# A change to a kernel

A Trainium2 kernel in raw Bass. Each change is traced through the code before it is run; then its result is given, and at the end why.

## The inputs

From the reference program:

~~~python
D_MODEL = 1024
BATCH = 1
SEQ = 256
DEPTH = 2
DEC_BATCH = 1
DEC_SEQ = 256
PAST_LEN = 128
GLA_HEADS = 4
GLA_DK = 64
GLA_DV = 128
GLA_KW = GLA_HEADS * GLA_DK
GLA_WIDTH = GLA_HEADS * GLA_DV
GLA_GATE_RANK = 16
GLA_GATE_TEMP = 16.0
GLA_CHUNK = 64
HY_WIDTH = D_MODEL - GLA_WIDTH
HY_ORDER = 2
HY_DIRS = 2
HY_SHORT = 3
HY_BANDS = 8
HY_EMB = 1 + 2 * HY_BANDS
HY_FFN = 64
HY_N_FILT = HY_ORDER * HY_DIRS * HY_WIDTH
HY_FAST_DECAY = 0.3
HY_SLOW_DECAY = 1.5
HY_DECAY_TARGET = 1e-2
D_FF = -(-8 * D_MODEL // (3 * 256)) * 256
NORM_EPS = 1e-6
IN_SIZES = (GLA_KW, GLA_KW, GLA_WIDTH, GLA_WIDTH, 2 * GLA_GATE_RANK, (HY_ORDER + 1) * HY_WIDTH)
IN_WIDTH = sum(IN_SIZES)
kernel_name = "hybrid_gla_hyena_encoder"
_drawn_inputs = setup_inputs
def setup_inputs(seed: int = 0) -> dict:
    key = jax.random.key(seed)
    keys = jax.random.split(key, 26)
    def nrm(i, shape, scale):
        return scale * jax.random.normal(keys[i], shape, jnp.float32)
    L = DEPTH
    return {
        'x_prompt': nrm(0, (BATCH, SEQ, D_MODEL), 1.0),
        'x_sample': nrm(1, (DEC_BATCH, DEC_SEQ, D_MODEL), 1.0),
        'norm_mix': 1.0 + nrm(2, (L, D_MODEL), 0.02),
        'w_in': nrm(3, (L, D_MODEL, IN_WIDTH), D_MODEL ** -0.5),
        'gla_wg_f': nrm(4, (L, GLA_GATE_RANK, GLA_KW), GLA_GATE_RANK ** -0.5),
        'gla_bg_f': nrm(5, (L, GLA_KW), 0.1),
        'gla_wg_b': nrm(6, (L, GLA_GATE_RANK, GLA_KW), GLA_GATE_RANK ** -0.5),
        'gla_bg_b': nrm(7, (L, GLA_KW), 0.1),
        'gla_norm': 1.0 + nrm(8, (L, GLA_DV), 0.02),
        'hy_conv_w': nrm(9, (L, HY_SHORT, (HY_ORDER + 1) * HY_WIDTH), 0.5),
        'hy_conv_b': nrm(10, (L, (HY_ORDER + 1) * HY_WIDTH), 0.02),
        'hy_w1': nrm(11, (L, HY_EMB, HY_FFN), HY_EMB ** -0.5),
        'hy_b1': nrm(12, (L, HY_FFN), 0.1),
        'hy_freq1': 1.0 + nrm(13, (L, HY_FFN), 0.02),
        'hy_w2': nrm(14, (L, HY_FFN, HY_FFN), HY_FFN ** -0.5),
        'hy_b2': nrm(15, (L, HY_FFN), 0.1),
        'hy_freq2': 1.0 + nrm(16, (L, HY_FFN), 0.02),
        'hy_w3': nrm(17, (L, HY_FFN, HY_N_FILT), 0.01),
        'hy_skip': nrm(18, (L, HY_ORDER, HY_WIDTH), 0.1),
        'hy_norm': 1.0 + nrm(19, (L, HY_WIDTH), 0.02),
        'w_out': nrm(20, (L, D_MODEL, D_MODEL), D_MODEL ** -0.5),
        'norm_ffn': 1.0 + nrm(21, (L, D_MODEL), 0.02),
        'w_gate': nrm(22, (L, D_MODEL, D_FF), D_MODEL ** -0.5),
        'w_up': nrm(23, (L, D_MODEL, D_FF), D_MODEL ** -0.5),
        'w_down': nrm(24, (L, D_FF, D_MODEL), D_FF ** -0.5),
        'norm_final': 1.0 + nrm(25, (D_MODEL,), 0.02),
    }
def setup_inputs(seed=0):
    import zlib
    import numpy as np
    out = dict(_drawn_inputs(seed))
    spreads = {}
    factors = {'gla_bg_f': 3.488,
     'gla_bg_b': 3.5,
     'gla_norm': 5.228,
     'hy_freq1': 3.156,
     'hy_freq2': 2.682,
     'hy_norm': 2.991,
     'norm_ffn': 2.913,
     'norm_final': 2.812}
    for name, (base, spread) in spreads.items():
        noise = np.random.default_rng([zlib.crc32(name.encode()), seed]).standard_normal(out[name].shape)
        drawn = base * np.exp(spread * noise) if base else spread * noise
        out[name] = jnp.asarray(drawn.astype(out[name].dtype))
    for name, factor in factors.items():
        out[name] = (out[name] * factor).astype(out[name].dtype)
    return out
~~~

## The kernel

This version passes the check below. Parts that the changes do not touch are left out, as marked.

~~~python
import math
from contextlib import ExitStack
import numpy as np
import concourse.bass as bass
from concourse import mybir
F32 = mybir.dt.float32
F32R = mybir.dt.float32r
U8 = mybir.dt.uint8
ALU = mybir.AluOpType
ACT = mybir.ActivationFunctionType
P = 128
D_MODEL, SEQ, NSEQ, DEPTH = 1024, 256, 2, 2
TOK = SEQ * NSEQ
HEADS, DK, DV, RANK, TEMP = 4, 64, 128, 16, 16.0
HY, ORDERS = 512, 2
EMB, FFN_HY = 17, 64
D_FF = 2816
EPS = 1e-6
KT = D_MODEL // P
FT = D_FF // P
# ... lines 21 to 24 left out
U_OUT = 25
U_DOWN = U_OUT + KT
UNITS = U_DOWN + FT
# ... lines 28 to 40 left out
LEVELS = (128, 64, 32, 16, 8, 4, 2, 1)
MASKED = (16, 8, 4, 2, 1)
BLOCK = 64
NEAR = 2 * MASKED[0]
STEPS = ((0,), (1, 2), (3, 4, 5), (6, 7))
STEP_OF = (0, 1, 1, 2, 2, 2, 3, 3)
PUTS = (0, 0, 0, 3)
FACT = 6
# ... lines 49 to 61 left out
C_CW = 0
# ... lines 63 to 70 left out
C_Z = C_F2 + 1
C_MISC = C_Z + P
C_W3 = C_MISC + ORDERS * HY
C_W1 = C_W3 + ORDERS * HY
C_W2 = C_W1 + FFN_HY
N_PAR = C_W2 + P
SKIP_ROW = 64
K_ID = 0
K_FEAT = K_ID + P + P // 2
K_DFT = K_FEAT + SEQ
K_INV = K_DFT + 2 * 2 * P
K_WIN = K_INV + 4 * P
N_CST = K_WIN + 2 * HY
COMPS = 4
F_NET1, F_NET2 = 5, 8
F_HALVES = {12 + n: (n // 4, n // 2 % 2, n % 2) for n in range(8)}
SPARE = 5
OPENING = (("m1", 0), ("m2", 0), ("m1", 1), ("m2", 1), ("m1", 2), ("m2", 2), ("m6", 0), ("m6", 1), ("m5", 0), ("m7", 0),
           ("m7", 1), ("m4", 0), ("m3", 0), ("m4", 1), ("m5", 1), ("m6", 2), ("m3", 1))
EARLY = 2
ITEMS = OPENING + tuple((m, p + d) for p in range(EARLY, FT)
                        for m, d in (("m6", 0), ("m5", 0), ("m7", 0), ("m1", 1), ("m2", 1), ("m4", 0), ("m3", 0))
                        if p + d < FT and (m, p + d) != OPENING[-2])
LAST = FT - 1
CLOSING = (("m6", LAST), ("m3", LAST - 1), ("m7", LAST), ("m5", LAST), ("m4", LAST), ("m3", LAST))
ITEMS = ITEMS[:-len(CLOSING)] + CLOSING
N_ITEMS = len(ITEMS)
# ... lines 98 to 103 stand in the diff
REST_RANK = [sum(rest_on_vector(i) == rest_on_vector(j) for i in range(j + 1)) for j in range(N_ITEMS)]
N_VECTOR = sum(rest_on_vector(j) for j in range(N_ITEMS))
def raw_room(p):
    return "spec" if p == 1 else "u" if p == 0 or p % 2 else "ring"
# ... lines 108 to 113 left out
def chain_bank(p):
    return (2, 3, 5)[p] if p < 3 else 2 + (p + 1) % 2
def chain_before(p):
    return None if p < 3 else p - 3 if p < 5 else p - 2
def fourth_bank(p):
    return 7 if p and p % 2 == 0 else 4
# ... lines 120 to 132 left out
class Signal:
    def __init__(self, sem, per_layer):
        self.sem, self.per_layer = sem, per_layer
    def at(self, L, n):
        return L * self.per_layer + n
class Steps:
    def __init__(self, sem):
        self.sem, self.n = sem, 0
    def next(self):
        self.n += 1
        return self.n
def build(nc, x_d, units_d, pairs_d, par_d, cst_d, mask_d, gain_d, y_d):
    with ExitStack() as ctx:
        base = (nc.sbuf_base + 63) // 64 * 64
        place = [base]
        def sb(name, cols, dt=F32, at=None):
            size = cols * (1 if dt == U8 else 4)
            off = at
            if at is None:
                off = place[0]
                place[0] += (size + 31) // 32 * 32
            return nc.alloc_sbuf_tensor_at(name, [P, cols], dt, offset=off)
# ... lines 155 to 162 stand in the diff
        cst = sb("cst", N_CST)
        mask = sb("mask", len(MASKED) * NEAR, U8)[:, :].rearrange("p (l c) -> p l c", l=len(MASKED))
        par = sb("par", N_PAR)
        xs_at = place[0]
        xs = sb("xs", 2 * D_MODEL)[:, :].rearrange("p (r d) -> p r d", r=2)
        gain_at = place[0]
# ... lines 169 to 176 left out
        silu = sb("silu", 3 * SEQ, at=xs_at)[:, :].rearrange("p (r t) -> p r t", r=3)
        u2 = sb("u2", 2 * SEQ, at=xs_at + 12 * SEQ)[:, :].rearrange("p (r t) -> p r t", r=2)
# ... lines 179 to 192 left out
        vt_at = place[0]
# ... lines 194 to 199 left out
        spec = sb("spec", (COMPS + 2) * HY)[:, :].rearrange("p (f c) -> p f c", f=COMPS + 2)
        query_at = place[0]
        query = (sb("query0", TOK)[:, :], sb("query1", TOK, at=gain_at + 4 * SEQ)[:, :])
        sel = sb("sel", 2)
        sign = sb("sign", 1)
        hid_n = sb("hid_n", SEQ, at=spec_at + 16 * HY)
        assert place[0] <= nc.sbuf_usable_end, (place[0], nc.sbuf_usable_end)
        net_at = u_at + 8 * 4 * TOK
        high_at = net_at - 4 * FT * TOK
        assert mix + 4 * FT * TOK <= high_at and high_at == vt_at - 8 * TOK
        hid_rooms = sb("hid", FT * TOK, at=mix)[:, :].rearrange("p (f t) -> p f t", f=FT)
        lo_rooms = sb("hid_lo", FT * TOK, F32R, at=mix)[:, :].rearrange("p (f t) -> p f t", f=FT)
# ... lines 212 to 230 stand in the diff
            return 18 + f if f < 4 else f - 2 if f < 20 else f - 20
        ab = [t.rearrange("p (t k) c -> p t k c", t=2) for t in (spec[:, 0:COMPS], u[:, 8:12])]
        arg = sb("arg", SEQ, at=net_at)
        turn = sb("turn", SEQ, at=net_at + 4 * SEQ)
        hid1 = sb("hid1", SEQ, at=net_at + 8 * SEQ)
        hid_a = sb("hid_a", SEQ, at=gain_at)
# ... lines 237 to 250 left out
        feat = cst[0:EMB, K_FEAT:K_FEAT + SEQ]
# ... lines 252 to 255 left out
        win = cst[:, K_WIN:N_CST].rearrange("p (t c) -> p t c", t=2)
        ps = ctx.enter_context(nc.psum_tensor("ps", [P, 8, TOK], F32))
# ... lines 258 to 267 left out
        def item_raw(j):
            m, p = ITEMS[j]
            raw = raws[raw_room(p)]
            if m in SUMS and p >= EARLY:
                return ps[:, {"m5": 0, "m7": 1, "m6": 6, "m4": 0}[m], :]
# ... lines 273 to 280 stand in the diff
            return ps[:, OUT_BANKS[tt][n], :].rearrange("p (k t) -> p k t", k=4)
        def net_bank(L, n):
            return 6 + n if L == 0 else SPARE
# ... lines 284 to 290 left out
        s_par, s_gain = sem("s_par"), sem("s_gain")
# ... lines 292 to 301 left out
        xsd = Signal(sem("s_xsd"), 2 * TT)
# ... lines 303 to 315 left out
        prod_done = Signal(sem("s_prod_done"), N_ITEMS)
# ... lines 317 to 320 left out
        m1c = Signal(sem("s_m1c"), FT)
        u2c = Signal(sem("s_u2c"), FT)
        u3c = Signal(sem("s_u3c"), FT)
        gate1 = Signal(sem("s_gate1"), FT)
        silu1 = Signal(sem("s_silu1"), FT)
        silu2 = Signal(sem("s_silu2"), FT)
        up1 = Signal(sem("s_up1"), FT)
# ... lines 328 to 333 stand in the diff
        sqd = Signal(sem("s_sqd"), 2)
# ... lines 335 to 350 left out
        net = Signal(sem("s_net"), 2)
        turned = Signal(sem("s_turned"), 2)
        sine = Signal(sem("s_sine"), 2)
# ... lines 354 to 360 stand in the diff
        zp = Signal(sem("s_zp"), 4)
# ... lines 362 to 398 left out
        pls = Steps(sem("s_pls"))
# ... lines 400 to 422 left out
        def _(sp):
# ... lines 424 to 465 left out
            for L in range(DEPTH):
                for n in range(UNITS):
# ... lines 468 to 481 left out
                    if n == U_OUT - 3:
                        sp.wait_ge(xsd.sem, xsd.at(2 * L + 1, 0))
# ... lines 484 to 491 stand in the diff
            for tt in range(TT):
                if tt == TT - 1:
                    sp.wait_ge(xsd.sem, xsd.at(2 * DEPTH, 2 * tt + 1))
                    sp.dma_start(y_d[tt][:, half(0)], x[:, tt, half(0)]).then_inc(s_y, 16)
                    sp.wait_ge(s_fin, 1)
                    sp.dma_start(y_d[tt][:, half(1)], x[:, tt, half(1)]).then_inc(s_y, 16)
# ... lines 498 to 502 left out
        def _(act):
# ... lines 504 to 559 left out
            def x_round_keep(L, tt):
                for n in range(2):
# ... lines 562 to 564 left out
                    nc.scalar.activation(keep[:, 4 * n:4 * n + 4, tok(tt)], bank, ACT.Copy).then_inc(fhi.sem, 1)
            def last_rows_hi(L, tt):
                act.wait_ge(xt.sem, xt.at(2 * L + 1, 2 * tt + 2))
                nc.scalar.activation(h_hi[:, 4:8, tok(tt)], ps[:, OUT_BANKS[tt][1], :].rearrange("p (k t) -> p k t", k=4),
                                     ACT.Copy).then_inc(shi.sem, 1)
            def sum_round(L, dst, src, done):
# ... lines 571 to 587 stand in the diff
            def copy_up(L, p):
                act.wait_ge(s_half[raw_room(p), 0], half_value(L, p))
# ... lines 590 to 592 left out
                else:
                    act.wait_ge(item_lo_v.sem, item_lo_v.at(L, REST_RANK[NUMBER["m7", p - 1]]))
                nc.scalar.activation(ps[:, 1, :], raws[raw_room(p)][:, 1], ACT.Copy).then_inc(upc.sem, 1)
# ... lines 596 to 602 stand in the diff
                b = 2 * L + 1
# ... lines 604 to 653 left out
            def hid_round(L, f):
                if f < 4:
                    act.wait_ge(hid1d.sem, hid1d.at(L, f + 1))
                    act.wait_ge(hid2d.sem, hid2d.at(L, f + 1))
                    act.wait_ge(slo_p.sem, slo_p.at(L, 4))
# ... lines 659 to 664 stand in the diff
                nc.scalar.activation(oss[:, 0:1], ones[:, 0:1], ACT.Sqrt)
# ... lines 666 to 692 left out
            def round_tile(L, n):
                act.wait_ge(normed.sem, normed.at(L, n + 1))
                dst, src = (mg_hi[:, n], silu_r[:, n]) if n < HEADS else (mh_hi[:, n - HEADS], u[:, 8 + n - HEADS])
# ... lines 696 to 704 stand in the diff
                    if n % COMPS < 2:
                        act.wait_ge(kfp.sem, kfp.at(L, n + 1))
                        nc.scalar.activation(kf[:, n // COMPS, n % 2], ps[:, 6 + n % 2, :], ACT.Copy)\
# ... lines 708 to 829 left out
            for L in range(DEPTH):
# ... lines 831 to 918 left out
                for p in range(EARLY, FT):
                    if p == LAST:
# ... lines 921 to 932 stand in the diff
                    copy_u3(L, p)
                    for m in ("m5", "m7") if p + 1 < LAST else ("m7", "m5"):
                        hi_item(L, NUMBER[m, p + 1])
                    copy_m1(L, p + 1)
                    if L + 1 < DEPTH and p == F_NET1 + 2:
                        sine_of(L + 1, 0, hid1, FFN_HY)
                    if L + 1 < DEPTH and p == F_NET2 + 2:
                        sine_of(L + 1, 1, hid_a, P)
                    if p + 2 < FT:
                        hi_item(L, NUMBER["m1", p + 2])
                        copy_up(L, p + 2)
# ... lines 944 to 950 stand in the diff
                    hi_unit(L * UNITS + U_DOWN + f + 2)
# ... lines 952 to 956 left out
                else:
# ... lines 958 to 962 left out
                    nc.scalar.activation(x[:, TT - 1, half(1)], xs[:, 0, half(1)], ACT.Copy,
                                         scale=rs[:, TT - 1:TT]).then_inc(s_fin, 1)
        @block.gpsimd
        def _(pool):
# ... lines 967 to 976 left out
            def sum_rest(L, tt, done, lo, raw, hi, first):
                pool.wait_ge(shi.sem, shi.at(L, done))
                own = slice(P * (tt - 2), P * (tt - 2) + P)
                to = slice(P * (tt - 2 + first), P * (tt - 2 + first) + P)
                nc.gpsimd.tensor_tensor(lo[:, :, to], raw[:, :, own], hi[:, :, to].bitcast(F32),
                                        ALU.subtract).then_inc(slo_p.sem, 1)
            def reduce_rest(L, n, rows):
# ... lines 984 to 992 left out
                for c in TURN_PARTS:
                    a = pls.next()
                    nc.gpsimd.tensor_scalar(hid_b[0:rows, :], k, c, None, ALU.mult).then_inc(pls.sem, 1)
                    pool.wait_ge(pls.sem, a)
                    a = pls.next()
# ... lines 998 to 1012 stand in the diff
                                        hi_rooms[:, hi_room(f)].bitcast(F32), ALU.subtract).then_inc(hlo.sem, 1)
            def rest_tile(L, n):
                pool.wait_ge(ahi.sem, ahi.at(L, n + 1))
                if n < HEADS:
                    lo, src, hi = mg_lo[:, n], silu_r[:, n], mg_hi[:, n]
                else:
                    lo, src, hi = mh_lo[:, n - HEADS], u[:, 8 + n - HEADS], mh_hi[:, n - HEADS]
# ... lines 1020 to 1045 left out
            for L in range(DEPTH):
# ... lines 1047 to 1067 left out
                sum_rest(L, 2, 4, h_lo[:, 0:4], s3_raw, h_hi[:, 0:4], 2)
                sum_rest(L, 3, 6, h_lo[:, 0:4], s3_raw, h_hi[:, 0:4], 2)
                lo_item(L, 10)
                lo_item(L, 11)
# ... lines 1072 to 1080 stand in the diff
                        if p == F_NET1 + 1:
# ... lines 1082 to 1090 stand in the diff
                    if f + 4 < FT:
                        hid_rest(L, f + 4)
            pool.wait_ge(s_gain, 16 * (2 * DEPTH + 1))
            pool.wait_ge(xres.sem, xres.at(2 * DEPTH - 1, 2 * TT))
            nc.gpsimd.tensor_tensor(xs[:, 0, half(1)], x[:, TT - 1, half(1)], gain[:, half(1)], ALU.mult).then_inc(s_xg, 1)
        @block.vector
        def _(v):
# ... lines 1098 to 1150 left out
            def outer_sums(L, p):
# ... lines 1152 to 1158 left out
                    v.wait_ge(item_lo_v.sem, item_lo_v.at(L, REST_RANK[NUMBER["m4", p - 1]]))
# ... lines 1160 to 1163 left out
                nc.vector.tensor_tensor(ps[:, 1, :], raw[:, 2], ps[:, 1, :], ALU.subtract).then_inc(t13.sem, 1)
                nc.vector.tensor_tensor(ps[:, 6, :], raw[:, 2], ps[:, 0, :], ALU.subtract).then_inc(t2.sem, 1)
            def fourth_sum(L, p):
                v.wait_ge(item_lo_v.sem, item_lo_v.at(L, REST_RANK[NUMBER["m5", p]]))
# ... lines 1168 to 1183 stand in the diff
                    .then_inc(hid1d.sem, 1)
# ... lines 1185 to 1192 stand in the diff
                v.wait_ge(shi.sem, shi.at(L, 1 if tt == 2 else 3))
                nc.vector.tensor_tensor(s3_raw[:, :, own], keep[:, 0:4, own], rows_of(tt, 0), ALU.subtract).then_inc(ssum.sem, 1)
                v.wait_ge(ssum.sem, ssum.at(L, done + 1))
                nc.vector.tensor_tensor(rows_of(tt, 0), rows_of(tt, 1), s3_raw[:, :, own], ALU.subtract).then_inc(ssum.sem, 1)
# ... lines 1197 to 1278 left out
            def reduce_turn(L, n, rows, bank, b, f):
# ... lines 1280 to 1295 left out
                for c in TURN_PARTS:
                    a = dve.next()
                    nc.vector.scalar_tensor_tensor(out=t, in0=k, scalar=-c, in1=t, op0=ALU.mult,
                                                   op1=ALU.add).then_inc(dve.sem, 1)
                    v.wait_ge(dve.sem, a)
# ... lines 1301 to 1307 stand in the diff
                nc.vector.memset(hid_a[FFN_HY:P, 0:1], 0.0).then_inc(hidab.sem, 1)
            def window(L, o, t):
                bank = w3_bank(L, 2 * t)
                v.wait_ge(abp.sem, abp.at(L, 2 * o + t + 1))
                nc.vector.tensor_tensor(ab[o][:, t], ps[:, bank:bank + 2, :],
                                        win[:, t].unsqueeze(1).to_broadcast([P, 2, HY]), ALU.mult).then_inc(abr.sem, 1)
# ... lines 1314 to 1326 stand in the diff
                    v.wait_ge(zabs.sem, zabs.at(L, h + 1))
                    nc.vector.tensor_scalar(zneg[:, h], ps[:, 2 + h, :], par[:, C_BG + h:C_BG + h + 1], 0.0,
                                            ALU.add, ALU.min).then_inc(zmin.sem, 1)
                nc.vector.memset(bt.rearrange("p h (s t) -> p (h s) t", s=NSEQ)[DK:P, :, 0:1], 0.0)
            def evacuate(L, t):
# ... lines 1332 to 1334 left out
                scale, fwd, bwd = (DK ** -0.5, g2, g1) if kind == "q" else (1.0, g1, g2)
                for n in range(2):
                    h = 2 * i + n
                    rows = slice(DK * n, DK * n + DK)
# ... lines 1339 to 1341 left out
            def gate_sums(L, h):
                v.wait_ge(zln.sem, zln.at(L, h + 1))
                v.wait_ge(zmin.sem, zmin.at(L, h + 1))
                for s in range(NSEQ):
                    cols = slice(SEQ * s, SEQ * s + SEQ)
# ... lines 1347 to 1452 left out
            for L in range(DEPTH):
# ... lines 1454 to 1532 left out
                norm_ffn(L)
# ... lines 1534 to 1539 stand in the diff
                            arg_of(L + 1, 0, FFN_HY, C_B1, C_F1)
                        if p == F_NET2 + 1:
                            arg_of(L + 1, 1, P, C_B2, C_F2)
                        if p == F_NET2 + 3:
# ... lines 1544 to 1550 left out
                    if p + 1 < LAST:
                        lo_item(L, NUMBER["m5", p + 1])
                        fourth_sum(L, p + 1)
                        lo_item(L, NUMBER["m7", p + 1])
                    elif p + 1 == LAST:
                        lo_item(L, NUMBER["m7", p + 1])
                        lo_item(L, NUMBER["m5", p + 1])
# ... lines 1558 to 1565 stand in the diff
                    norm_final(2 * L + 2)
        @block.tensor
        def _(pe):
            def passes(out, g, k, act_hi, act_lo, start, stop):
                hi, lo = (w_tile(g, part)[:, P * k:P * k + P] for part in range(2))
# ... lines 1571 to 1573 left out
            def rows(banks, g, act_hi, act_lo, start, stop, fresh=False):
                hi, lo = w_tile(g, 0), w_tile(g, 1)
# ... lines 1576 to 1614 left out
                    nc.tensor.matmul(ps[:, 4, 0:P], ident, ident, start=True, stop=True)
            def net_one(L):
# ... lines 1617 to 1627 stand in the diff
                if t:
                    pe.wait_ge(abr.sem, abr.at(L, 2 * o + 1))
                elif o:
# ... lines 1631 to 1641 left out
            def filter_half(L, p, o, t, n):
                if n:
                    pe.wait_ge(wayr.sem, wayr.at(L - 1, 2 * o + t + 1))
                elif o or t:
                    pe.wait_ge(abr.sem, abr.at(L, 2 * o + t))
# ... lines 1647 to 1657 stand in the diff
                pe.wait_ge(rest_sem(j).sem, rest_sem(j).at(L, REST_RANK[j]))
# ... lines 1659 to 1675 stand in the diff
                        pe.wait_ge(slo_p.sem, slo_p.at(L, 2))
                    pe.wait_ge(u2c.sem, u2c.at(L, p + 1))
                    out, start = chain(p), False
                elif m == "m4":
# ... lines 1680 to 1689 left out
                else:
                    if p == 0:
                        pe.wait_ge(slo_p.sem, slo_p.at(L, 4))
                    pe.wait_ge(up2d.sem, up2d.at(L, p + 1))
                    out, start = fourth(p), False
# ... lines 1695 to 1704 stand in the diff
                for n in range(a, b):
# ... lines 1706 to 1712 stand in the diff
                    elif o:
                        pe.wait_ge(kfs.sem, kfs.at(L, o))
                    nc.tensor.matmul(ps[:, 6 + n % 2, :], dft[:, n % 2, e], ab[o][:, e, n % 2], start=True, stop=True)\
                        .then_inc(kfp.sem, 1)
            def low_rank_gates(L):
                for h in range(HEADS):
                    if h == 0:
                        pe.wait_ge(glrt.sem, glrt.at(L, 1))
                    rows = slice(2 * RANK * h, 2 * RANK * h + 2 * RANK)
# ... lines 1722 to 1895 left out
            for L in range(DEPTH):
# ... lines 1897 to 1956 left out
                for j in range(2, N_ITEMS):
                    product(L, j)
# ... lines 1959 to 1969 stand in the diff
                    g = L * UNITS + U_DOWN + f
                    pe.wait_ge(hlo.sem, hlo.at(L, f + 1))
                    for tt in range(TT):
                        if f == 0 and tt == 0 and L + 1 < DEPTH:
                            pe.wait_ge(abr.sem, abr.at(L + 1, 4))
# ... lines 1975 to 1982 left out
                for tt in range(TT):
                    if L + 1 == DEPTH and tt == TT - 1:
                        for n in range(2):
                            out = ps[:, DOWN_BANKS[tt][n], :]
                            for f in range(FT - GROUP, FT):
                                hi, lo = (w_tile(L * UNITS + U_DOWN + f, part)[:, half(n)] for part in range(2))
# ... lines 1989 to 2026 left out
    win = np.exp(-pos[:, None] * deltas).reshape(P, -1)
# ... lines 2028 to 2043 left out
    cols = [np.tile(w_in[:, 1536:1568], (1, 4)) if kind == "glr" else w_in[:, first[kind] + P * i:first[kind] + P * i + P]
            for kind, i in KINDS]
    return np.concatenate([
        tiles(np.concatenate(cols, axis=1)), a["w_out"][L].reshape(KT, P, D_MODEL), a["w_down"][L].reshape(FT, P, D_MODEL),
    ])
def pack_pairs(a, L):
    gate, up = (a[k][L].reshape(2, KT // 2, P, FT, P).transpose(3, 0, 2, 1, 4).reshape(FT, 2, P, -1) for k in ("w_gate", "w_up"))
    return np.stack([np.concatenate([gate[:, 0], up[:, 0]], axis=-1), np.concatenate([up[:, 1], gate[:, 1]], axis=-1)], axis=1)
def pack_par(a, L):
    par = np.zeros((P, N_PAR), np.float32)
# ... lines 2054 to 2068 left out
        rows = slice(FFN_HY * d, FFN_HY * (d + 1))
        par[rows, C_B2] = a["hy_b2"][L]
        par[rows, C_F2] = a["hy_freq2"][L]
# ... lines 2072 to 2074 left out
    for row in (0, SKIP_ROW):
# ... lines 2076 to 2101 left out
~~~

## The check

Each version is built for the chip and then run in the instruction-level simulator with its race detector on. The run must end, and the outputs must be finite and agree with the reference within bounds. A version can fail by a data race, a semaphore race, a deadlock, NaN or inf, wrong values, a read of memory that it has not written, or a refusal by the build. The simulator fills memory that was never written with NaN and refuses most reads of bytes that still belong to an earlier tile.

## Change 1, to the kernel above

~~~diff
--- before.py
+++ after.py
@@ -98,6 +98,9 @@
 NUMBER = {item: j for j, item in enumerate(ITEMS)}
 ASIDE_ITEMS = 4
 SUMS = ("m5", "m6", "m7", "m4")
+WIDE = 4
+def wide(m, p):
+    return p >= WIDE and m in ("m1", "m6", "m7", "m4")
 def rest_on_vector(j):
     m, p = ITEMS[j]
     return j < ASIDE_ITEMS or (m in SUMS and p >= EARLY)
@@ -155,8 +158,8 @@
         def sem(name):
             return ctx.enter_context(nc.semaphore(name))
         x = sb("x", TT * D_MODEL)[:, :].rearrange("p (t d) -> p t d", t=TT)
-        h_hi = sb("h_hi", KT * TOK, F32R)[:, :].rearrange("p (k t) -> p k t", k=KT)
-        h_lo = sb("h_lo", KT * TOK, F32R)[:, :].rearrange("p (k t) -> p k t", k=KT)
+        h_parts = sb("h_parts", 2 * KT * TOK, F32R)[:, :].rearrange("p (v k t) -> p v k t", v=2, k=KT)
+        h_hi, h_lo = h_parts[:, 0], h_parts[:, 1]
         w_raw = sb("w_raw", RAW * 1024)[:, :].rearrange("p (r c) -> p r c", r=RAW)
         w_hi = sb("w_hi", RING * 1024, F32R)[:, :].rearrange("p (r c) -> p r c", r=RING)
         w_lo = sb("w_lo", RING * 1024, F32R)[:, :].rearrange("p (r c) -> p r c", r=RING)
@@ -212,19 +215,22 @@
         hi_rooms = sb("hid_hi", FT * TOK, F32R, at=high_at)[:, :].rearrange("p (f t) -> p f t", f=FT)
         m1_of = sb("m1_of", 3 * SEQ, at=high_at)[:, :].rearrange("p (r t) -> p r t", r=3)
         up2 = sb("up2", 2 * SEQ, at=query_at)[:, :].rearrange("p (r t) -> p r t", r=2)
+        m1w = sb("m1w", 2 * TOK, at=high_at)[:, :].rearrange("p (r t) -> p r t", r=2)
+        u2w = sb("u2w", 2 * TOK, at=xs_at + 12 * SEQ)[:, :].rearrange("p (r t) -> p r t", r=2)
+        u3w = (sb("u3w0", TOK, at=gain_at + 8 * SEQ)[:, :], sb("u3w1", TOK, at=query_at)[:, :])
+        hid_m = sb("hid_m", SEQ, at=xs_at + 28 * SEQ)
         s_raw_at = mix + 8 * 4 * TOK
         s3_raw = sb("s3_raw", 4 * SEQ, at=s_raw_at)[:, :].rearrange("p (k t) -> p k t", k=4)
-        sum_hi = sb("sum_hi", 3 * 4 * SEQ, F32R, at=vt_at)[:, :].rearrange("p (n k t) -> p n k t", n=3, k=4)
-        sum_lo = sb("sum_lo", 3 * 4 * SEQ, F32R, at=vt_at + 48 * SEQ)[:, :].rearrange("p (n k t) -> p n k t", n=3, k=4)
+        sum_parts = sb("sum_parts", 24 * SEQ, F32R, at=vt_at)[:, :].rearrange("p (v n k t) -> p v n k t", v=2, n=3, k=4)
+        sum_hi, sum_lo = sum_parts[:, 0], sum_parts[:, 1]
         assert vt_at + 96 * SEQ == u_at
         keep = sb("keep", 8 * SEQ, at=u_at + 16 * TOK)[:, :].rearrange("p (k t) -> p k t", k=8)
         s4_raw = keep[:, 4:8]
         raws = {"u": u[:, 0:4], "spec": spec[:, 0:4], "ring": w_raw.rearrange("p r (b c) -> p (r b) c", c=BLOCK_COLS)}
         FIRST, SECOND = slice(0, SEQ), slice(SEQ, TOK)
-        factor = {"m1": (h_hi[:, 0:4, FIRST], h_lo[:, 0:4, FIRST]), "m2": (h_hi[:, 4:8, FIRST], h_lo[:, 4:8, FIRST]),
-                  "m4": (h_hi[:, 4:8, SECOND], h_lo[:, 4:8, SECOND]), "m7": (h_hi[:, 0:4, SECOND], h_lo[:, 0:4, SECOND]),
-                  "m5": (sum_hi[:, 0], sum_lo[:, 0]), "m6": (sum_hi[:, 1], sum_lo[:, 1]),
-                  "m3": (sum_hi[:, 2], sum_lo[:, 2])}
+        factor = {"m1": h_parts[:, :, 0:4, FIRST], "m2": h_parts[:, :, 4:8, FIRST],
+                  "m4": h_parts[:, :, 4:8, SECOND], "m7": h_parts[:, :, 0:4, SECOND],
+                  "m5": sum_parts[:, :, 0], "m6": sum_parts[:, :, 1], "m3": sum_parts[:, :, 2]}
         def lo_room(f):
             return (f + 14) % FT
         def hi_room(f):
@@ -273,8 +279,14 @@
             return spec[:, 4 + p] if m == "m6" else raw[:, {"m1": 0, "m2": 3, "m3": 2, "m5": 0, "m7": 1, "m4": 3}[m]]
         def chain(p):
             return ps[:, chain_bank(p), FIRST]
+        def both(p):
+            return ps[:, chain_bank(p), :]
         def direct(p):
-            return ps[:, chain_bank(p), SECOND]
+            return ps[:, chain_bank(p), SECOND] if p < WIDE else ps[:, SPARE, FIRST]
+        def wide_u2(p):
+            return u2w[:, (p + 1) % 2]
+        def wide_gate(p):
+            return spec[:, 4 + p % 2]
         def fourth(p):
             return ps[:, fourth_bank(p), FIRST]
         def rows_of(tt, n):
@@ -328,6 +340,12 @@
         up2d = Signal(sem("s_up2d"), FT)
         hid1d = Signal(sem("s_hid1d"), FT)
         hid2d = Signal(sem("s_hid2d"), FT)
+        m1f = Signal(sem("s_m1f"), FT - WIDE)
+        u2f = Signal(sem("s_u2f"), FT - WIDE)
+        u3f = Signal(sem("s_u3f"), FT - WIDE)
+        g2c = Signal(sem("s_g2c"), FT - WIDE)
+        g2f = Signal(sem("s_g2f"), FT - WIDE)
+        skipd = Signal(sem("s_skipd"), 2)
         wayp = Signal(sem("s_wayp"), 4)
         wayr = Signal(sem("s_wayr"), 4)
         argd = Signal(sem("s_argd"), 2)
@@ -354,7 +372,6 @@
         hidab = Signal(sem("s_hidab"), 1)
         abp = Signal(sem("s_abp"), 4)
         abr = Signal(sem("s_abr"), 4)
-        abw = Signal(sem("s_abw"), 4)
         kfp = Signal(sem("s_kfp"), 8)
         kfc = Signal(sem("s_kfc"), 4)
         kfs = Signal(sem("s_kfs"), 2)
@@ -484,8 +501,9 @@
                         sp.wait_ge(pair.sem, pair.at(L, 16))
                         sp.wait_ge(abp.sem, abp.at(L, 4))
                         sp.dma_start(gain[:, :], gain_d[2 * L + 1]).then_inc(s_gain, 16)
-                    if n == U_DOWN:
+                    if n == U_DOWN + 4:
                         sp.wait_ge(xsd.sem, xsd.at(2 * L + 2, 0))
+                        sp.wait_ge(hid2d.sem, hid2d.at(L, FT))
                         if L + 1 < DEPTH:
                             sp.wait_ge(abp.sem, abp.at(L + 1, 4))
                         sp.dma_start(gain[:, :], gain_d[2 * L + 2]).then_inc(s_gain, 16)
@@ -571,17 +589,34 @@
                 act.wait_ge(ssum.sem, ssum.at(L, done))
                 nc.scalar.activation(dst, src, ACT.Copy).then_inc(shi.sem, 1)
             def copy_m1(L, p):
+                if p >= WIDE:
+                    act.wait_ge(prod_done.sem, prod_done.at(L, NUMBER["m1", p] + 1))
+                    act.wait_ge(gate1.sem, gate1.at(L, max(WIDE, p - 1)))
+                    nc.scalar.activation(m1w[:, p % 2], both(p), ACT.Copy).then_inc(m1c.sem, 1)
+                    return
                 act.wait_ge(prod_done.sem, prod_done.at(L, NUMBER["m2", p] + 1))
                 if p >= 3:
                     act.wait_ge(gate1.sem, gate1.at(L, p - 2))
                 nc.scalar.activation(m1_of[:, p % 3], chain(p), ACT.Copy).then_inc(m1c.sem, 1)
             def copy_u2(L, p):
                 act.wait_ge(prod_done.sem, prod_done.at(L, NUMBER["m6", p] + 1))
+                if p >= WIDE:
+                    act.wait_ge(up1.sem, up1.at(L, p - 1))
+                    if p == WIDE:
+                        act.wait_ge(up2d.sem, up2d.at(L, WIDE))
+                    nc.scalar.activation(wide_u2(p), both(p), ACT.Copy).then_inc(u2c.sem, 1)
+                    return
                 if p >= 2:
                     act.wait_ge(up1.sem, up1.at(L, p - 1))
                 nc.scalar.activation(u2[:, p % 2], chain(p), ACT.Copy).then_inc(u2c.sem, 1)
             def copy_u3(L, p):
                 act.wait_ge(prod_done.sem, prod_done.at(L, NUMBER["m7", p] + 1))
+                if p >= WIDE:
+                    if p == WIDE:
+                        act.wait_ge(xsd.sem, xsd.at(2 * L + 2, 0))
+                    act.wait_ge(hid2d.sem, hid2d.at(L, p - 1))
+                    nc.scalar.activation(u3w[p % 2], both(p), ACT.Copy).then_inc(u3c.sem, 1)
+                    return
                 if p >= 2:
                     act.wait_ge(up2d.sem, up2d.at(L, p - 1))
                 nc.scalar.activation(u3[:, p % 2], chain(p), ACT.Copy).then_inc(u3c.sem, 1)
@@ -596,7 +631,15 @@
             def silu_first(L, p):
                 act.wait_ge(gate1.sem, gate1.at(L, p + 1))
                 nc.scalar.activation(silu[:, p % 3], silu[:, p % 3], ACT.Silu).then_inc(silu1.sem, 1)
+            def copy_gate(L, p):
+                act.wait_ge(prod_done.sem, prod_done.at(L, NUMBER["m4", p] + 1))
+                act.wait_ge(hid2d.sem, hid2d.at(L, p - 1))
+                nc.scalar.activation(wide_gate(p), both(p), ACT.Copy).then_inc(g2c.sem, 1)
             def silu_second(L, p):
+                if p >= WIDE:
+                    act.wait_ge(g2f.sem, g2f.at(L, p - WIDE + 1))
+                    nc.scalar.activation(wide_gate(p)[:, FIRST], wide_gate(p)[:, FIRST], ACT.Silu).then_inc(silu2.sem, 1)
+                    return
                 act.wait_ge(prod_done.sem, prod_done.at(L, NUMBER["m4", p] + 1))
                 nc.scalar.activation(chain(p), chain(p), ACT.Silu).then_inc(silu2.sem, 1)
             def norm_ffn(L):
@@ -659,6 +702,7 @@
                 else:
                     act.wait_ge(prod_done.sem, prod_done.at(L, N_ITEMS))
                     act.wait_ge(hid1d.sem, hid1d.at(L, FT if f >= 20 else f + 1))
+                    act.wait_ge(hid2d.sem, hid2d.at(L, FT if f >= 20 else f + 1))
                 nc.scalar.activation(hi_rooms[:, hi_room(f)], hid_rooms[:, lo_room(f)], ACT.Copy).then_inc(hhi.sem, 1)
             def norm_start():
                 act.wait_ge(s_ones, 1)
@@ -696,9 +740,9 @@
                 nc.scalar.activation(dst, src, ACT.Copy).then_inc(ahi.sem, 1)
             def sine_of(L, n, dst, rows):
                 act.wait_ge(turned.sem, turned.at(L, n + 1))
-                if L == 0 and n:
+                if n:
                     act.wait_ge(s_sign, 1)
-                    nc.scalar.activation(hid_n[:, :], arg[:, :], ACT.Sin, scale=sign[:, 0:1])
+                    nc.scalar.activation((hid_m if L else hid_n)[:, :], arg[:, :], ACT.Sin, scale=sign[:, 0:1])
                 nc.scalar.activation(dst[0:rows, :], arg[0:rows, :], ACT.Sin).then_inc(sine.sem, 1)
             def filter_copy(L, a, b):
                 for n in range(a, b):
@@ -921,12 +965,16 @@
                         hi_item(L, NUMBER["m4", p])
                         hi_item(L, NUMBER["m3", p])
                         copy_u2(L, p)
+                        silu_second(L, p - 1)
                         hi_unit(L * UNITS + U_DOWN)
                         copy_u3(L, p)
                         hi_unit(L * UNITS + U_DOWN + 1)
+                        copy_gate(L, p)
                         silu_second(L, p)
                         continue
                     copy_u2(L, p)
+                    if p - 1 >= WIDE:
+                        silu_second(L, p - 1)
                     hi_item(L, NUMBER["m4", p])
                     for m, q in (("m3", p), ("m6", p + 1)) if p + 1 < LAST else (("m6", LAST), ("m3", p)):
                         hi_item(L, NUMBER[m, q])
@@ -944,7 +992,10 @@
                     silu_first(L, p + 1)
                     if p + 2 < FT:
                         hi_item(L, NUMBER["m2", p + 2])
-                    silu_second(L, p)
+                    if p >= WIDE:
+                        copy_gate(L, p)
+                    else:
+                        silu_second(L, p)
                     if 3 <= p < 7:
                         hid_round(L, p - 3)
                 for f in range(FT - 2):
@@ -998,15 +1049,22 @@
                     nc.gpsimd.tensor_tensor(t, t, hid_b[0:rows, :], ALU.subtract).then_inc(pls.sem, 1)
                     pool.wait_ge(pls.sem, a)
                 nc.gpsimd.tensor_scalar(t, t, PI_BELOW, -PI_BELOW, ALU.min, ALU.max).then_inc(turned.sem, 1)
-            def window_sums(L, o, t):
-                pool.wait_ge(abr.sem, abr.at(L, 2 * o + t + 1))
-                if t == 0:
-                    a = pls.next()
-                    nc.gpsimd.tensor_tensor(spec[0:1, 5], spec[0:1, 5], par[0:1, C_MISC + o * HY:C_MISC + (o + 1) * HY],
-                                            ALU.add).then_inc(pls.sem, 1)
-                    pool.wait_ge(pls.sem, a)
-                nc.gpsimd.tensor_tensor(ab[o][:, t, 0], spec[:, 4], spec[:, 5], ALU.add)
-                nc.gpsimd.tensor_tensor(ab[o][:, t, 1], spec[:, 4], spec[:, 5], ALU.subtract).then_inc(abw.sem, 1)
+            def skip_row(L, o):
+                pool.wait_ge(abr.sem, abr.at(L, 2 * o + 1))
+                row = ab[o][0:1, 0, 0]
+                nc.gpsimd.tensor_tensor(row, row, par[0:1, C_MISC + o * HY:C_MISC + (o + 1) * HY], ALU.add)\
+                    .then_inc(skipd.sem, 1)
+            def fold(L, p, t, copied, at, done):
+                pool.wait_ge(copied.sem, copied.at(L, at))
+                nc.gpsimd.tensor_tensor(t[:, FIRST], t[:, FIRST], t[:, SECOND], ALU.add).then_inc(done.sem, 1)
+            def fold_m1(L, p):
+                fold(L, p, m1w[:, p % 2], m1c, p + 1, m1f)
+            def fold_u2(L, p):
+                fold(L, p, wide_u2(p), u2c, p + 1, u2f)
+            def fold_u3(L, p):
+                fold(L, p, u3w[p % 2], u3c, p + 1, u3f)
+            def fold_gate(L, p):
+                fold(L, p, wide_gate(p), g2c, p - WIDE + 1, g2f)
             def hid_rest(L, f):
                 pool.wait_ge(hhi.sem, hhi.at(L, f + 1))
                 nc.gpsimd.tensor_tensor(lo_rooms[:, lo_room(f)], hid_rooms[:, lo_room(f)],
@@ -1072,9 +1130,19 @@
                 sum_rest(L, 2, 9, sum_lo[:, 2], s4_raw, sum_hi[:, 2], 0)
                 sum_rest(L, 3, 10, sum_lo[:, 2], s4_raw, sum_hi[:, 2], 0)
                 for j in range(12, N_ITEMS):
+                    m, p = ITEMS[j]
+                    if m == "m3" and WIDE <= p < LAST:
+                        fold_u2(L, p)
                     if not rest_on_vector(j):
                         lo_item(L, j)
-                    m, p = ITEMS[j]
+                    if m == "m2" and p - 2 >= WIDE:
+                        fold_gate(L, p - 2)
+                    if m == "m3" and WIDE <= p < LAST:
+                        fold_u3(L, p)
+                    if m == "m3" and WIDE <= p + 1 < FT:
+                        fold_m1(L, p + 1)
+                    if m == "m3" and p == LAST - 1:
+                        fold_gate(L, p)
                     if m == "m3" and 4 <= p < 8:
                         hid_rest(L, p - 4)
                     if m == "m3" and L + 1 < DEPTH:
@@ -1082,9 +1150,12 @@
                             reduce_rest(L + 1, 0, FFN_HY)
                         if p == F_NET2 + 1:
                             reduce_rest(L + 1, 1, P)
-                    if L + 1 < DEPTH and m == "m2" and F_HALVES.get(p - 2, (0, 0, 0))[2]:
-                        window_sums(L + 1, *F_HALVES[p - 2][:2])
+                    if L + 1 < DEPTH and m == "m2" and F_HALVES.get(p - 2, (0, 1, 0))[1:] == (0, 1):
+                        skip_row(L + 1, F_HALVES[p - 2][0])
+                fold_u2(L, LAST)
                 lo_unit(L * UNITS + U_DOWN)
+                fold_u3(L, LAST)
+                fold_gate(L, LAST)
                 lo_unit(L * UNITS + U_DOWN + 1)
                 for f in range(FT):
                     lo_unit(L * UNITS + U_DOWN + f + 2)
@@ -1168,16 +1239,29 @@
                 nc.vector.tensor_tensor(ps[:, 0, :], raws[raw_room(p)][:, 3], ps[:, 6, :], ALU.subtract).then_inc(t4.sem, 1)
             def gate_first(L, p):
                 v.wait_ge(prod_done.sem, prod_done.at(L, NUMBER["m2", p] + 1))
-                v.wait_ge(m1c.sem, m1c.at(L, p + 1))
-                nc.vector.tensor_tensor(silu[:, p % 3], direct(p), m1_of[:, p % 3], ALU.add).then_inc(gate1.sem, 1)
+                if p >= WIDE:
+                    v.wait_ge(m1f.sem, m1f.at(L, p - WIDE + 1))
+                else:
+                    v.wait_ge(m1c.sem, m1c.at(L, p + 1))
+                m1 = m1w[:, p % 2, FIRST] if p >= WIDE else m1_of[:, p % 3]
+                nc.vector.tensor_tensor(silu[:, p % 3], direct(p), m1, ALU.add).then_inc(gate1.sem, 1)
             def up_second(L, p):
                 v.wait_ge(prod_done.sem, prod_done.at(L, NUMBER["m5", p] + 1))
+                if p >= WIDE:
+                    v.wait_ge(u3f.sem, u3f.at(L, p - WIDE + 1))
+                    to = u3w[p % 2][:, FIRST]
+                    nc.vector.tensor_tensor(to, fourth(p), to, ALU.add).then_inc(up2d.sem, 1)
+                    return
                 v.wait_ge(u3c.sem, u3c.at(L, p + 1))
                 nc.vector.tensor_tensor(up2[:, p % 2], fourth(p), u3[:, p % 2], ALU.add).then_inc(up2d.sem, 1)
             def up_first(L, p):
                 v.wait_ge(prod_done.sem, prod_done.at(L, NUMBER["m3", p] + 1))
-                v.wait_ge(u2c.sem, u2c.at(L, p + 1))
-                nc.vector.tensor_tensor(fourth(p), fourth(p), u2[:, p % 2], ALU.add).then_inc(up1.sem, 1)
+                if p >= WIDE:
+                    v.wait_ge(u2f.sem, u2f.at(L, p - WIDE + 1))
+                else:
+                    v.wait_ge(u2c.sem, u2c.at(L, p + 1))
+                part = wide_u2(p)[:, FIRST] if p >= WIDE else u2[:, p % 2]
+                nc.vector.tensor_tensor(fourth(p), fourth(p), part, ALU.add).then_inc(up1.sem, 1)
                 v.wait_ge(silu1.sem, silu1.at(L, p + 1))
                 v.wait_ge(up1.sem, up1.at(L, p + 1))
                 nc.vector.tensor_tensor(hid_rooms[:, lo_room(p), FIRST], fourth(p), silu[:, p % 3], ALU.mult)\
@@ -1185,8 +1269,8 @@
             def hidden_second(L, p):
                 v.wait_ge(silu2.sem, silu2.at(L, p + 1))
                 v.wait_ge(up2d.sem, up2d.at(L, p + 1))
-                nc.vector.tensor_tensor(hid_rooms[:, lo_room(p), SECOND], chain(p), up2[:, p % 2], ALU.mult)\
-                    .then_inc(hid2d.sem, 1)
+                gate, up = (wide_gate(p)[:, FIRST], u3w[p % 2][:, FIRST]) if p >= WIDE else (chain(p), up2[:, p % 2])
+                nc.vector.tensor_tensor(hid_rooms[:, lo_room(p), SECOND], gate, up, ALU.mult).then_inc(hid2d.sem, 1)
             def first_sums(L, tt):
                 b, own, done = 2 * L + 1, slice(P * (tt - 2), P * (tt - 2) + P), 2 * (tt - 2)
                 v.wait_ge(xt.sem, xt.at(b, 2 * tt + 2))
@@ -1301,7 +1385,7 @@
                 nc.vector.tensor_scalar(t, t, PI_BELOW, -PI_BELOW, ALU.min, ALU.max).then_inc(turned.sem, 1)
             def arg_of(L, n, rows, b, f):
                 v.wait_ge(net.sem, net.at(L, n + 1))
-                nc.vector.tensor_scalar(arg[0:rows, :], ps[0:rows, SPARE, 0:SEQ], par[0:rows, b:b + 1], par[0:rows, f:f + 1],
+                nc.vector.tensor_scalar(arg[0:rows, :], ps[0:rows, SPARE, SECOND], par[0:rows, b:b + 1], par[0:rows, f:f + 1],
                                         ALU.add, ALU.mult).then_inc(argd.sem, 1)
             def hidden_pair(L):
                 v.wait_ge(sine.sem, sine.at(L, 2))
@@ -1314,13 +1398,11 @@
             def window_half(L, p, o, t, n):
                 if n == 0:
                     v.wait_ge(wayp.sem, wayp.at(L - 1, 2 * o + t + 1))
-                    if t or o:
-                        v.wait_ge(abw.sem, abw.at(L - 1, 2 * o + t))
                 else:
                     v.wait_ge(abp.sem, abp.at(L, 2 * o + t + 1))
                 cols = slice(SEQ * n, SEQ * n + SEQ)
-                nc.vector.tensor_tensor(spec[:, 4, cols], ps[:, SPARE, FIRST], win[:, t, cols], ALU.mult)
-                nc.vector.tensor_tensor(spec[:, 5, cols], ps[:, fourth_bank(p), SECOND], win[:, t, cols], ALU.mult)\
+                nc.vector.tensor_tensor(ab[o][:, t, 0, cols], ps[:, SPARE, SECOND], win[:, t, cols], ALU.mult)
+                nc.vector.tensor_tensor(ab[o][:, t, 1, cols], ps[:, fourth_bank(p), SECOND], win[:, t, cols], ALU.mult)\
                     .then_inc(abr.sem if n else wayr.sem, 1)
             def gate_parts(L):
                 for h in range(HEADS):
@@ -1534,6 +1616,8 @@
                 for p in range(EARLY, FT):
                     up_first(L, p - 1)
                     lo_item(L, NUMBER["m4", p])
+                    if p - 1 >= WIDE:
+                        hidden_second(L, p - 1)
                     if L + 1 < DEPTH:
                         if p == F_NET1 + 1:
                             v.wait_ge(s_par, 16 * (L + 2))
@@ -1558,8 +1642,10 @@
                         fourth_sum(L, p + 1)
                     if p + 1 < FT:
                         gate_first(L, p + 1)
-                    hidden_second(L, p)
+                    if p < WIDE:
+                        hidden_second(L, p)
                 up_first(L, FT - 1)
+                hidden_second(L, FT - 1)
                 if L + 1 < DEPTH:
                     norm(2 * L + 2)
                 else:
@@ -1617,11 +1703,11 @@
                 pe.wait_ge(s_par, 16 * (L + 1))
                 if L == 0:
                     pe.wait_ge(s_feat, 16)
-                nc.tensor.matmul(ps[0:FFN_HY, net_bank(L, 0), 0:SEQ], par[0:EMB, C_W1:C_W1 + FFN_HY], feat, start=True,
+                nc.tensor.matmul(ps[0:FFN_HY, net_bank(L, 0), SECOND if L else FIRST], par[0:EMB, C_W1:C_W1 + FFN_HY], feat, start=True,
                                  stop=True).then_inc(net.sem, 1)
             def net_two(L):
                 pe.wait_ge(sine.sem, sine.at(L, 1))
-                nc.tensor.matmul(ps[:, net_bank(L, 1), 0:SEQ], par[0:FFN_HY, C_W2:C_W2 + P], hid1[0:FFN_HY, :],
+                nc.tensor.matmul(ps[:, net_bank(L, 1), SECOND if L else FIRST], par[0:FFN_HY, C_W2:C_W2 + P], hid1[0:FFN_HY, :],
                                  start=True, stop=True).then_inc(net.sem, 1)
             def filters(L, o, t):
                 bank = w3_bank(L, 2 * t)
@@ -1647,11 +1733,9 @@
                 else:
                     pe.wait_ge(hidab.sem, hidab.at(L, 1))
                 at = C_W3 + o * HY + SEQ * n
-                outs = (ps[:, SPARE, FIRST], ps[:, fourth_bank(p), SECOND])
-                for way in range(2):
-                    rows = slice(FFN_HY * way, FFN_HY * way + FFN_HY)
-                    last = nc.tensor.matmul(outs[way], hid_a[rows, t:SEQ:2], par[rows, at:at + SEQ], start=way == 0,
-                                            stop=True, skip_group_check=True)
+                for out, signed in ((ps[:, SPARE, SECOND], hid_a), (ps[:, fourth_bank(p), SECOND], hid_m)):
+                    last = nc.tensor.matmul(out, signed[:, t:SEQ:2], par[:, at:at + SEQ], start=False, stop=True,
+                                            skip_group_check=True)
                 last.then_inc(abp.sem if n else wayp.sem, 1)
             def product(L, j):
                 m, p = ITEMS[j]
@@ -1659,17 +1743,35 @@
                 if m == "m1":
                     if p == 0:
                         pe.wait_ge(flo.sem, flo.at(L, 3))
+                    elif p >= WIDE + 2:
+                        pe.wait_ge(g2c.sem, g2c.at(L, chain_before(p) - WIDE + 1))
                     elif p >= 3:
                         pe.wait_ge(hid2d.sem, hid2d.at(L, chain_before(p) + 1))
                     out, start = chain(p), True
                 elif m == "m2":
                     if p == 0:
                         pe.wait_ge(flo.sem, flo.at(L, 4))
-                    out, start = direct(p), False
+                    if p == WIDE:
+                        pe.wait_ge(hid2d.sem, hid2d.at(L, 3))
+                    elif p > WIDE:
+                        pe.wait_ge(gate1.sem, gate1.at(L, p))
+                    if L + 1 < DEPTH:
+                        if p in (F_NET1 + 2, F_NET2 + 2):
+                            pe.wait_ge(argd.sem, argd.at(L, 1 + (p == F_NET2 + 2)))
+                        if p - 1 in F_HALVES:
+                            o, t, n = F_HALVES[p - 1]
+                            if n:
+                                pe.wait_ge(abr.sem, abr.at(L + 1, 2 * o + t + 1))
+                            else:
+                                pe.wait_ge(wayr.sem, wayr.at(L, 2 * o + t + 1))
+                    out, start = direct(p), p >= WIDE
                 elif m == "m6":
                     if p == 0:
                         pe.wait_ge(slo_v.sem, slo_v.at(L, 3))
-                    pe.wait_ge(gate1.sem, gate1.at(L, p + 1))
+                    if p >= WIDE:
+                        pe.wait_ge(m1c.sem, m1c.at(L, p + 1))
+                    else:
+                        pe.wait_ge(gate1.sem, gate1.at(L, p + 1))
                     out, start = chain(p), False
                 elif m == "m7":
                     if p == 0:
@@ -1695,10 +1797,15 @@
                 hi, lo = item_tile(L, j, 0), item_tile(L, j, 1)
                 for k in range(KT // 2):
                     cols = slice(P * k, P * k + P)
-                    nc.tensor.matmul(out, hi[:, cols], factor[m][0][:, k], start=start and k == 0, stop=False,
-                                     skip_group_check=True)
-                    nc.tensor.matmul(out, hi[:, cols], factor[m][1][:, k], start=False, stop=False, skip_group_check=True)
-                    last = nc.tensor.matmul(out, lo[:, cols], factor[m][0][:, k], start=False, stop=k == KT // 2 - 1,
+                    if wide(m, p):
+                        nc.tensor.matmul(both(p).rearrange("p (v t) -> p v t", v=2), hi[:, cols], factor[m][:, :, k],
+                                         start=start and k == 0, stop=False, skip_group_check=True)
+                    else:
+                        nc.tensor.matmul(out, hi[:, cols], factor[m][:, 0, k], start=start and k == 0, stop=False,
+                                         skip_group_check=True)
+                        nc.tensor.matmul(out, hi[:, cols], factor[m][:, 1, k], start=False, stop=False,
+                                         skip_group_check=True)
+                    last = nc.tensor.matmul(out, lo[:, cols], factor[m][:, 0, k], start=False, stop=k == KT // 2 - 1,
                                             skip_group_check=True)
                 last.then_inc(prod_done.sem, 1)
             def filter_spectra(L, a, b):
@@ -1706,7 +1813,8 @@
                     if n % 4 == 0 and L == 0:
                         pe.wait_ge(abr.sem, abr.at(L, 2 + n // 2))
                     if n % 4 == 0 and L:
-                        pe.wait_ge(abw.sem, abw.at(L - 1, 4))
+                        pe.wait_ge(abr.sem, abr.at(L, 4))
+                        pe.wait_ge(skipd.sem, skipd.at(L - 1, 2))
                     o, e = n // COMPS, n % COMPS // 2
                     if e:
                         pe.wait_ge(kfc.sem, kfc.at(L, 2 * o + n % 2 + 1))
@@ -1959,11 +2067,13 @@
                     m, p = ITEMS[j]
                     if L + 1 < DEPTH and m == "m3":
                         if p == F_NET1:
-                            pe.wait_ge(hid2d.sem, hid2d.at(L, 3))
+                            pe.wait_ge(gate1.sem, gate1.at(L, F_NET1 + 2))
                             net_one(L + 1)
                         if p == F_NET2:
+                            pe.wait_ge(gate1.sem, gate1.at(L, F_NET2 + 2))
                             net_two(L + 1)
                     if L + 1 < DEPTH and m == "m5" and p in F_HALVES:
+                        pe.wait_ge(gate1.sem, gate1.at(L, p + 1))
                         filter_half(L + 1, p, *F_HALVES[p])
                 b = 2 * L + 2
                 for f in range(FT - GROUP):
~~~

### Trace

1. Hunks in order.
- Adds `WIDE = 4` and `wide(m, p)` for m1, m6, m7, m4.
- `h_parts` and `sum_parts` join the hi and lo halves; `factor` gains a v axis.
- New rooms: `m1w`, `u2w`, `u3w`, `hid_m`.
- `direct(p)` moves to bank 5 FIRST from p=4; `both`, `wide_u2`, `wide_gate` are added.
- Adds semaphores m1f, u2f, u3f, g2c, g2f, skipd; drops abw.
- SP: the gain load moves to `U_DOWN + 4`, with a hid2d wait.
- ACT: full-bank copies, `copy_gate`, a delayed `silu_second`, a hid2d wait in `hid_round`, and `hid_m` in `sine_of`.
- Pool: folds and `skip_row` replace `window_sums`.
- Vector: operands change, `hidden_second` moves one trip later, `window_half` writes `ab` directly.
- PE: 512-column matmuls, new waits, net and filter outputs in bank 5 SECOND.

2. Is the wide matmul legal and does it sum correctly? `factor["m1"][:, :, k]` is [128, 2, 256] and `both(p)` viewed as (v t) is 2 x 256, one 2 KiB bank. FIRST gets hi·h_hi plus lo·h_hi; SECOND gets hi·h_lo. The fold `t[:, FIRST] + t[:, SECOND]` is the old three-pass sum. m1 starts at k == 0 and clears the bank; later passes find both halves set. m6, m7 and m4 keep accumulating, so each copy holds a running sum as before. `sum_lo` falls at 12*SEQ floats = 48*SEQ bytes, its old address.

3. Chain banks. For p=4 the bank is 3, for p=5 bank 2, for p=6 bank 3. m1(5) waits hid2d 4, so `hidden_second(3)` has left bank 2. m1(6) waits `g2c.at(L, 1)`, which is `copy_gate(4)`. Between passes m6 waits `m1c.at(L, p + 1)` and m7 waits u2c; m4's wait is left out. ACT is then the only reader of a wide chain bank, since `hidden_second` reads `wide_gate` in SBUF.

4. Bank 5 is now shared by direct, net and filter. m2(4) waits hid2d 3, freeing chain(2). m2(5) waits gate1 5, which is `gate_first(4)`. `net_one` follows m3(5), when m2(6) is already issued; it waits gate1 7, so direct(6) has been read before its `start=True` clears bits. m2(7) waits argd 1 before writing beside `arg_of`'s source. `net_two` follows m3(8), waits gate1 10, and m2(10) waits argd 2. No pair on bank 5 is left unordered here.

5. Filter halves use `start=False`. Could stale bits make SECOND accumulate? The PSUM page of the Trainium skill says a starting matmul clears the whole bank's bits on its quadrants. m2(12) starts in bank 5 over 128 partitions before filter(12), so SECOND is clear and is overwritten; m2(13) clears it again for the next. On `fourth_bank(p)` the earlier way-1 matmul also had start False, and `m5` opens that bank in lines left out. m2(p+1) waits wayr or abr before the following m4 and m3, so m3(p) does not write the fourth bank while `window_half(p)` reads it.

6. Does the sign form give the old values? Old: k0 = fwd+bwd+skip, k1 = fwd-bwd-skip at row 0, t=0. New: `skip_row` touches only k0, and `hid_m` column 0 is not zeroed by `hidden_pair`. Row 0 with t=0 is position 0, and the k1 component meets a sine part, zero there if dft is what its use suggests. Layer 0 already builds `hid_n` without zeroing column 0. The dft table is left out, so this is likely, not proved.

7. Is `hid_m` written in full first? `sine_of(L+1, 1, hid_a, P)` at p=10 reads all 128 rows of `arg` and writes `hid_m` before the increment on `hid_a`. ACT is strict FIFO per the Trainium skill's TensorE page; PE gets there through sine 2, then hidab. `hid_m` spans xs_at+28*SEQ to 32*SEQ = 8192 bytes, the end of xs. Its last reader, filter(19), precedes abp 4, which vector waits for before `norm` rewrites xs.

8. Rooms. `m1w[0]` (p=4, bytes 0–2047) covers `m1_of` slots 0 and 1; gate1 4 ends their reads. p=5 takes 2048–4095 with the same wait, and p=6 waits gate1 5. `wide_u2(4)` is bytes 20*SEQ–28*SEQ; its wait `up2d.at(L, WIDE)` ends reads of old u3. `wide_u2(5)` covers old u2 and waits up1 4. `u3w[1]` overlays `up2`; copy_u3(5) waits hid2d 4. `u3w[0]` lies in gain; copy_u3(4) waits `xsd.at(2 * L + 2, 0)`, and the next gain load waits hid2d FT. `wide_gate` uses spec 4 and 5, no longer window targets; `copy_gate(p)` waits hid2d p-1.

9. Deadlock, middle trip p=10. ACT: copy_u2(10), then silu_second(9), needing g2f for 9. Pool folds gate 9 at item m2(11) after its rest; hi of m2(11) was issued in ACT trip 9, before copy_gate(9). Vector's hidden_second(9) waits that silu2, after up_first(9) and m4's rest. m4's hi follows silu_second(9), but vector waits for it without holding Pool. Then up_second(10) needs u3f: Pool at m3(10) folds u2(10), does the rest, folds u3(10), folds m1(11). gate_first(11) follows; silu_first(11), then copy_gate(10), which needs PE's m4(10) after m2(11). No cycle.

10. End. Pool at m3(20) folds u2, u3, m1(21), gate 20; copy_gate(20) needs silu_first(21), which needs fold_m1(21), already done. After the loop: fold_u2(21), one unit, fold_u3(21), fold_gate(21). m3(21) needs up2d 22 from fold_u3(21), whose copy follows hi_unit(U_DOWN) on ACT. Unit U_DOWN+4 is not needed before hid2d FT, so SP's new wait holds no FFN work.

11. The moved `hidden_second(21)` now follows `up_first(21)`. Any wait that used hid1d to imply hid2d loses that. `hid_round` gained the explicit hid2d line. PE's down projection writes PSUM banks after m3(21), and `copy_gate(21)` reads bank 2 + 22 % 2 = 2. The wait guarding that is in lines 1975–1982, left out; hlo 1 alone would not cover it. This stays open.

12. `filter_spectra` reads `ab` in layer 1: abr 4 covers the windows, skipd 2 the two skip rows, made at p-2 = 13 and 17. Pool folds touch SBUF only; each vector add takes at most one PSUM input.

13. Forecast: a pass. The riskiest new access is the `start=False` filter write in bank 5, closed by m2's `start = p >= WIDE` with the gate1 wait before it. The remaining doubt is a bank race at the down projection, behind unseen lines, and then the skip sign.

Verdict before the run: it passes the check (chance of passing: 76 in 100).

### Result

The version passed the check. It also gave the right result on a Trainium2 chip.

## Why change 1 passed

A near version failed with a data race:

~~~text
PsumBankConflict: PSUM bank conflict (core 0): DVE READ(ps) and the earlier PE WRITE(ps) both use PSUM bank 5, partitions 0-31, and nothing orders them: the earlier instruction is PE instruction #2091 and engine DVE is only synchronized with PE instructions through #2070.
Prior Instruction I-10209 :  PE Matmult wait:S[s_par]>=32 out=[dt.float32@ps_set+2816:[[4096, 64], [1, 256]]] in=[dt.float32@cst_54_set+192:[[2496, 17], [1, 256]], dt.float32@par_56_set+2237:[[2429, 17], [1, 64]]] start_tensor_calc=True stop_tensor_calc=True tile_size=(32, 64) tile_position=(0, 0)  update:S[s_net]++1
[cut]
~~~

From that version to this one:

~~~diff
--- before.py
+++ after.py
@@ -1756,4 +1756,13 @@
                     elif p > WIDE:
                         pe.wait_ge(gate1.sem, gate1.at(L, p))
+                    if L + 1 < DEPTH:
+                        if p in (F_NET1 + 2, F_NET2 + 2):
+                            pe.wait_ge(argd.sem, argd.at(L, 1 + (p == F_NET2 + 2)))
+                        if p - 1 in F_HALVES:
+                            o, t, n = F_HALVES[p - 1]
+                            if n:
+                                pe.wait_ge(abr.sem, abr.at(L + 1, 2 * o + t + 1))
+                            else:
+                                pe.wait_ge(wayr.sem, wayr.at(L, 2 * o + t + 1))
                     out, start = direct(p), p >= WIDE
                 elif m == "m6":
@@ -2059,9 +2068,11 @@
                     if L + 1 < DEPTH and m == "m3":
                         if p == F_NET1:
-                            pe.wait_ge(hid2d.sem, hid2d.at(L, 3))
+                            pe.wait_ge(gate1.sem, gate1.at(L, F_NET1 + 2))
                             net_one(L + 1)
                         if p == F_NET2:
+                            pe.wait_ge(gate1.sem, gate1.at(L, F_NET2 + 2))
                             net_two(L + 1)
                     if L + 1 < DEPTH and m == "m5" and p in F_HALVES:
+                        pe.wait_ge(gate1.sem, gate1.at(L, p + 1))
                         filter_half(L + 1, p, *F_HALVES[p])
                 b = 2 * L + 2
~~~

The easiest place to break is bank 5. From `WIDE` on, `direct(p)` is `ps[:, SPARE, FIRST]`, while `net_one`, `net_two` and one filter output write `SECOND` of that bank. The PSUM page decides it: two engines collide by bank and quadrant, even at disjoint columns.

`net_one(L + 1)` follows m3(5), and m2(6) was issued before m4(5) and m3(5). So `gate_first(L, 6)` may still be reading direct(6). The line that holds it is `pe.wait_ge(gate1.sem, gate1.at(L, F_NET1 + 2))`, value 7, reached by `gate_first(6)`.

The near version has only `hid2d.at(L, 3)` there. Its message names the write: the matmult waiting `S[s_par]>=32`, at ps offset 2816 = 5·512 + 256, which is `net_one`. The read is likely `gate_first(6)`: after m2(6) come 8 matmuls of wide m4(5) and 12 of m3(5), so the write is 21 instructions after m2's last, just as #2091 is 21 after #2070.

The same hunk puts gate1 waits before `net_two` and `filter_half`. The other hunk guards the reverse: m2 waits argd, wayr or abr, so its write follows vector's reads of `SECOND`. The near version lacks these waits too, but its message names only the `net_one` pair.

The trace in hindsight. The forecast was right. Step 4 decided it: `net_one` "waits gate1 7, so direct(6) has been read" is the pair behind the near version's message, and its argd values 1 and 2 recount. Step 13 names the gate1 wait for the filter write.



Step 6 rested on the unprinted dft table, and on a guess that layer 0 leaves column 0 unzeroed; the pass, on simulator and chip, settles the skip sign. Step 11 left the down projection against `copy_gate(21)` in bank 2 open, behind left-out lines; the race detector's pass settles it for the simulator. Step 8's place of old u3 and step 3's m4 wait were also not printed. Step 5 did not close `up_second` against the filter in the fourth bank: u3f, which follows m7(p), does.

To carry over. When a change moves an output into a PSUM bank that another product uses in its other half, check both directions between PE and the reader by bank and quadrant: the write must wait for the other half's earlier read, and the next product must wait for this output's read.
